# A change to a kernel

A Trainium2 kernel in Tile for eight cores. Each change is traced through the code before it is run; then its result is given, and at the end why.

## The inputs

From the reference program:

~~~python
D_MODEL = 2048
BATCH = 1
SEQ = 512
DEPTH = 1
GRID_W = 64
PLE_DIM = 256
HG_HEADS = 8
HG_DK = 128
HG_DV = 128
HG_W = HG_HEADS * HG_DK
HG_CHUNK = 64
NA_HEADS = 8
NA_HD = 128
NA_W = NA_HEADS * NA_HD
NA_KH = 8
NA_KW = 16
N_IN = 5 * HG_W + 4 * NA_W + 2 * D_MODEL
EPS = 1e-6
NEG = -1e30
F_MIN = 1e-6
kernel_name = "hybrid_hgrn2_natten_gated_encoder"
_SPLITS = [HG_W, 2 * HG_W, 3 * HG_W, 4 * HG_W, 5 * HG_W,
           5 * HG_W + NA_W, 5 * HG_W + 2 * NA_W, 5 * HG_W + 3 * NA_W,
           5 * HG_W + 4 * NA_W, 5 * HG_W + 4 * NA_W + D_MODEL]
_drawn_inputs = setup_float32
def setup_float32(seed: int = 0) -> dict:
    key = jax.random.key(0)
    ks = jax.random.split(key, 16)
    n = jax.random.normal
    f32 = jnp.float32
    return {
        "x": n(ks[0], (BATCH, SEQ, D_MODEL), f32),
        "p": n(ks[1], (DEPTH, BATCH, SEQ, PLE_DIM), f32),
        "norm_g": 1.0 + 0.02 * n(ks[2], (DEPTH, D_MODEL), f32),
        "w_in": n(ks[3], (DEPTH, D_MODEL, N_IN), f32) * D_MODEL ** -0.5,
        "hgrn_lb": n(ks[4], (DEPTH, 2, HG_W), f32),
        "hgrn_onorm": 1.0 + 0.02 * n(ks[5], (DEPTH, HG_DV), f32),
        "na_qnorm": 1.0 + 0.02 * n(ks[6], (DEPTH, NA_HD), f32),
        "na_knorm": 1.0 + 0.02 * n(ks[7], (DEPTH, NA_HD), f32),
        "na_rpb": 0.02 * n(ks[8], (DEPTH, NA_HEADS, 2 * NA_KH - 1, 2 * NA_KW - 1), f32),
        "w_branch_a": n(ks[9], (DEPTH, HG_W, D_MODEL), f32) * HG_W ** -0.5,
        "w_branch_b": n(ks[10], (DEPTH, NA_W, D_MODEL), f32) * NA_W ** -0.5,
        "w_out": n(ks[11], (DEPTH, D_MODEL, D_MODEL), f32) * D_MODEL ** -0.5,
        "ple_norm": 1.0 + 0.02 * n(ks[12], (DEPTH, D_MODEL), f32),
        "w_ple_gate": n(ks[13], (DEPTH, D_MODEL, D_MODEL), f32) * D_MODEL ** -0.5,
        "w_ple": n(ks[14], (DEPTH, PLE_DIM, D_MODEL), f32) * PLE_DIM ** -0.5,
    }
def setup_float32(seed=0):
    import zlib
    import numpy as np
    out = dict(_drawn_inputs(seed))
    spreads = {}
    factors = {'norm_g': 6.518,
     'hgrn_onorm': 24.705,
     'na_qnorm': 8.0,
     'na_knorm': 8.0,
     'na_rpb': 100.382,
     'ple_norm': 200.0,
     'w_ple_gate': 31.584,
     'p': 6.245,
     'w_ple': 6.248}
    for name, (base, spread) in spreads.items():
        noise = np.random.default_rng([zlib.crc32(name.encode()), seed]).standard_normal(out[name].shape)
        drawn = base * np.exp(spread * noise) if base else spread * noise
        out[name] = __import__('jax').numpy.asarray(drawn.astype(out[name].dtype))
    for name, factor in factors.items():
        out[name] = (out[name] * factor).astype(out[name].dtype)
    return out
def setup_inputs():
    return {k: jnp.asarray(v).astype(jnp.bfloat16) for k, v in setup_float32(0).items()}
~~~

## The kernel

This version passes the check below.

~~~python
import heapq
import itertools
import numpy as np
import ml_dtypes
import concourse.bass as bass
from concourse import mybir
BF = mybir.dt.bfloat16
FH = mybir.dt.float16
F32 = mybir.dt.float32
U8 = mybir.dt.uint8
AF = mybir.ActivationFunctionType
ALU = mybir.AluOpType
AX = mybir.AxisListType
ET = mybir.EngineType
ORDERED = {ET.PE, ET.Activation, ET.Pool, ET.SP, ET.DVE}
EPS = 1e-6
FMIN = 1e-6
NEG = -1e30
ALL8 = ("core_a", "core_b", "hbm")
PSCALE = 64.0
SSCALE = 2.0 ** -16
PERM = [8 * (15 - p % 16) + 7 - p // 16 for p in range(128)]
def input_shard_spec():
    return {
        "na_rpb": (None, ALL8, None, None),
        "w_branch_a": (None, None, ALL8),
        "w_branch_b": (None, None, ALL8),
        "w_out": (None, None, ALL8),
        "ple_norm": (None, ALL8),
        "w_ple_gate": (None, None, ALL8),
        "w_ple": (None, None, ALL8),
    }
def view(t, off, dims):
    a = t[:]
    return bass.AP(tensor=a.tensor, offset=a.offset + off, ap=[list(a.ap[0])] + [list(d) for d in dims])
def tables():
    s = np.arange(128)
    lv = np.zeros((128, 7, 128), np.uint8)
    for i in range(7):
        m = 1 << i
        lv[:, i, :] = ((s[:, None] // (2 * m)) == (s[None, :] // (2 * m))) & ((s[:, None] // m) != (s[None, :] // m))
    cm = np.zeros((128, 3, 32, 8), np.float32)
    for n, b in enumerate((0, 1, 3)):
        for q in range(128):
            c = 16 * b + q // 8
            c0 = min(max(c - 8, 0), 48)
            for j in range(32):
                cc = 16 * b - 8 + j
                if not (c0 <= cc < c0 + 16):
                    cm[q, n, j, :] = NEG
    return lv, cm[PERM].reshape(128, 768).astype(ml_dtypes.bfloat16)
def kernel(tc, ins, outs):
    nc = tc.nc
    out = outs[0]
    lvn, cmn = tables()
    lv_d = nc.inline_tensor(lvn.reshape(128, 896), name="lvmask")
    cm_d = nc.inline_tensor(cmn, name="colmask")
    idb_d = nc.inline_tensor(np.eye(128).astype(ml_dtypes.bfloat16), name="idbf")
    rev_d = nc.inline_tensor(np.eye(128)[PERM].astype(ml_dtypes.bfloat16), name="revbf")
    idh_d = nc.inline_tensor(np.eye(128).astype(np.float16), name="idfh")
    w_in = ins["w_in"]
    with (
        tc.sbuf_pool(name="c", bufs=1) as cp,
        tc.sbuf_pool(name="wp", bufs=4) as wp,
        tc.sbuf_pool(name="wk", bufs=2) as wk,
        tc.psum_pool(name="mm", bufs=3) as pmm,
        tc.psum_pool(name="lv", bufs=2) as plv,
        tc.psum_pool(name="ax", bufs=3) as pax,
        tc.tile_pool(name="dr", bufs=1, space=bass.MemoryType.DRAM) as dr,
    ):
        early = tc.sbuf_pool(name="early", bufs=1)
        ep = early.__enter__()
        with tc.manual_schedule(engines=ORDERED):
            nc.scalar.preload_act_table_set("sigmoid_and_others")
            nhalf = cp.tile([128, 4], F32, name="nhalf")
            nc.gpsimd.memset(nhalf[:], -0.5)
            rp = cp.tile([1, 512], BF, name="rp")
            nc.gpsimd.memset(rp[:], 0.0)
            idb = cp.tile([128, 128], BF, name="idb")
            idh = cp.tile([128, 128], FH, name="idh")
            prm = cp.tile([18, 128], BF, name="prm")
            prn = cp.tile([3, 128], BF, name="prn")
            xb = [ep.tile([128, 2048], BF, name=f"xb{b}") for b in range(4)]
            def load_x(b):
                nc.sync.dma_start(out=xb[b][:], in_=ins["x"][0, b * 128:(b + 1) * 128, :])
            zz = ep.tile([128, 128], FH, name="zz")
            nc.vector.memset(zz[:], 0.0)
            load_x(0)
            nc.sync.dma_start(out=idh[:], in_=idh_d[:])
            for b in range(1, 4):
                load_x(b)
            nc.scalar.dma_start(out=prm[0:16, :], in_=ins["norm_g"][0].rearrange("(k p) -> k p", p=128))
            nc.scalar.dma_start(out=prm[16:18, :], in_=ins["ple_norm"][0].rearrange("(k p) -> k p", p=128))
            nc.gpsimd.dma_start(out=prn[0:1, :], in_=ins["hgrn_onorm"][0:1, :])
            nc.gpsimd.dma_start(out=prn[1:2, :], in_=ins["na_qnorm"][0:1, :])
            nc.gpsimd.dma_start(out=prn[2:3, :], in_=ins["na_knorm"][0:1, :])
            nc.gpsimd.dma_start(out=rp[0:1, 16:481], in_=ins["na_rpb"][0].rearrange("h a b -> h (a b)"))
            pid = nc.sync.partition_id()
            def wcol(base, width=128):
                return w_in[0, :, bass.ds(pid * width + base, width)].rearrange("(k p) c -> p k c", p=128)
            wt = {}
            def load_w(nm, base):
                wt[nm] = wp.tile([128, 16, 128], BF, name="w_" + nm, tag="w")
                nc.sync.dma_start(out=wt[nm][:], in_=wcol(base))
            load_w("hf", 2048)
            load_w("hb", 3072)
            rpd = dr.tile([1, 512], BF, name="rpd")
            nc.sync.dma_start(out=rpd[:], in_=rp[:])
            lvm = cp.tile([128, 7, 128], U8, name="lvm")
            cmk = cp.tile([128, 3, 32, 8], BF, name="cmk")
            rev = cp.tile([128, 128], BF, name="rev")
            nc.sync.dma_start(out=lvm[:].rearrange("p a b -> p (a b)"), in_=lv_d[:])
            load_w("hq", 0)
            braw = cp.tile([128, 8, 32], BF, name="braw")
            ra = rpd[:]
            for r_ in range(8):
                nc.sync.dma_start(
                    out=braw[r_ * 16:(r_ + 1) * 16, :, :],
                    in_=bass.AP(tensor=ra.tensor, offset=ra.offset + 8 + 31 * r_, ap=[[1, 16], [31, 8], [1, 32]]))
            nc.sync.dma_start(out=cmk[:].rearrange("p a b c -> p (a b c)"), in_=cm_d[:])
            nc.sync.dma_start(out=rev[:], in_=rev_d[:])
            load_w("nq", 5120)
            load_w("nk", 6144)
            wv = wp.tile([128, 16, 256], BF, name="wv", tag="wm", bufs=3)
            nc.sync.dma_start(out=wv[:, :, 0:128], in_=wcol(1024))
            nc.sync.dma_start(out=wv[:, :, 128:256], in_=wcol(7168))
            ones = cp.tile([128, 128], BF, name="ones")
            nc.gpsimd.memset(ones[:], 1.0)
            epsb = cp.tile([128, 1], F32, name="epsb")
            nc.gpsimd.memset(epsb[:], EPS)
            qn = cp.tile([128, 512], FH, name="qn")
            kn = cp.tile([128, 640], FH, name="kn")
            nc.gpsimd.memset(kn[:, 0:64], 0.0)
            nc.gpsimd.memset(kn[:, 576:640], 0.0)
            vsh = cp.tile([128, 5, 128], FH, name="vsh")
            nc.gpsimd.memset(vsh[0:64, 0, :], 0.0)
            nc.gpsimd.memset(vsh[64:128, 4, :], 0.0)
            prt = cp.tile([128, 21], F32, name="prt")
            pg = cp.tile([128, 3], F32, name="pg")
            ss = cp.tile([128, 4], F32, name="ss")
            rs = cp.tile([128, 4], F32, name="rs")
            xs = [ep.tile([128, 2048], FH, name=f"xs{b}") for b in range(4)]
            sh = cp.tile([128, 4, 2], F32, name="sh")
            hT = [cp.tile([128, 512], FH, name=f"hT{k}") for k in range(16)]
            pp = pax.tile([128, 21], BF, name="pp", tag="ax")
            tps = [None] * 8
            RK = float(np.sqrt(2048.0))
            for k2 in range(8):
                pool, tag = ((pmm, "mm"), (plv, "lv"), (pax, "ax"))[(2, 2, 1, 1, 0, 0, 0, 2)[k2]]
                tps[k2] = pool.tile([128, 2, 512], FH, name="tp", tag=tag)
            def stats(b):
                c = 1120 if b == 3 else 1408
                nc.scalar.activation(xs[b][:, 0:c], xb[b][:, 0:c], AF.Square, accum_out=sh[:, b, 0:1])
                nc.vector.scalar_tensor_tensor(
                    out=xs[b][:, c:2048], in0=xb[b][:, c:2048], scalar=1.0, in1=xb[b][:, c:2048],
                    op0=ALU.mult, op1=ALU.mult, accum_out=sh[:, b, 1:2])
                nc.vector.scalar_tensor_tensor(out=ss[:, b:b + 1], in0=sh[:, b, 0:1], scalar=2048 * EPS, in1=sh[:, b, 1:2],
                                               op0=ALU.add, op1=ALU.add)
                nc.gpsimd.tensor_tensor(out=rs[:, b:b + 1], in0=ss[:, b:b + 1], in1=nhalf[:, 0:1], op=ALU.pow)
            def scale_t(b):
                for u in range(2):
                    us = slice(u * 1024, (u + 1) * 1024)
                    nc.vector.tensor_scalar(out=xs[b][:, us], in0=xb[b][:, us], scalar1=rs[:, b:b + 1], scalar2=RK,
                                            op0=ALU.mult, op1=ALU.mult)
                for k in range(16):
                    nc.tensor.transpose(tps[k // 2][:, k % 2, b * 128:(b + 1) * 128], xs[b][:, k * 128:(k + 1) * 128], idh[:])
            for _ in range(54):
                nc.tensor.transpose(tps[6][:, 1, 384:512], zz[:], zz[:])
            stats(0)
            nc.vector.tensor_copy(idb[:], idh[:])
            nc.tensor.transpose(pp[:, 0:18], prm[:], idb[0:18, 0:18])
            nc.vector.tensor_copy(prt[:, 0:18], pp[:, 0:18])
            stats(1)
            scale_t(0)
            stats(2)
            scale_t(1)
            stats(3)
            scale_t(2)
            scale_t(3)
            for k in range(16):
                if k // 2 in (0, 2, 3, 5, 6):
                    nc.vector.tensor_scalar(out=hT[k][:], in0=tps[k // 2][:, k % 2, :], scalar1=prt[:, k:k + 1], scalar2=None, op0=ALU.mult)
                else:
                    nc.scalar.activation(hT[k][:], tps[k // 2][:, k % 2, :], AF.Copy, scale=prt[:, k:k + 1])
            nc.vector.tensor_scalar(out=pg[:, 0:2], in0=prt[:, 16:18], scalar1=1.0 / PSCALE, scalar2=None, op0=ALU.mult)
        early.__exit__(None, None, None)
        late = tc.sbuf_pool(name="late", bufs=1, reuse_waits="tile")
        lp = late.__enter__()
        OA = cp.tile([128, 8, 512], FH, name="OA")
        OB = cp.tile([128, 8, 512], FH, name="OB")
        YH = [[cp.tile([128, 8, 256], FH, name=f"YH{h}{j}") for j in range(2)] for h in range(2)]
        XH = [[cp.tile([128, 8, 256], FH, name=f"XH{h}{j}") for j in range(2)] for h in range(2)]
        SQ = [cp.tile([128, 8, 4], FH, name=f"SQ{h}") for h in range(2)]
        OU = [lp.tile([128, 8, 256], BF, name=f"OU{b}") for b in range(4)]
        bufs = [OA, OB] + YH[0] + YH[1] + XH[0] + XH[1] + SQ + OU
        with (
            tc.collective(replica_groups=[list(range(8))], shared_outs=[t[:] for t in bufs], sems=len(bufs)) as cc,
            tc.manual_schedule(engines=ORDERED),
        ):
            def gather(i, mine):
                inc = cc.remote_dma_broadcast_einops(bufs[i][:], mine[:], remote_sem=cc.sems[i], repeat="R p f -> S p R f")
                cc.wait_inc(cc.sems[i], inc, acquire=[bufs[i][:]])
            clock = [0.0]
            pending = []
            serial = itertools.count()
            def at(delay, fn):
                heapq.heappush(pending, (clock[0] + delay, next(serial), fn))
            def tick(ns):
                clock[0] += ns
                while pending and pending[0][0] <= clock[0]:
                    heapq.heappop(pending)[2]()
            def drain():
                while pending:
                    t, _, fn = heapq.heappop(pending)
                    clock[0] = max(clock[0], t)
                    fn()
            def col_mm(w, c0=0):
                ps = pmm.tile([128, 512], F32, name="ps", tag="mm")
                for k in range(16):
                    nc.tensor.matmul(ps[:], w[:, k, c0:c0 + 128], hT[k][:], start=k == 0, stop=k == 15)
                    tick(263)
                return ps
            Ft = cp.tile([128, 2, 512], F32, name="Ft")
            Kt = cp.tile([128, 2, 512], FH, name="Kt")
            Qt = cp.tile([128, 2, 512], FH, name="Qt")
            for d, nm in enumerate(("hf", "hb")):
                ps = col_mm(wt[nm])
                nc.scalar.activation(Ft[:, d, :], ps[:], AF.Sigmoid)
                nc.scalar.activation(Kt[:, d, :], ps[:], AF.Sigmoid, scale=-1.0)
                nc.vector.tensor_scalar(out=Ft[:, d, :], in0=Ft[:, d, :], scalar1=FMIN, scalar2=None, op0=ALU.max)
                if d == 1:
                    load_w("hg", 4096)
            kd = cp.tile([128, 512], FH, name="kd")
            Fm = {1: Ft}
            for i in range(1, 8):
                m = 1 << i
                n = 512 // m
                Fm[m] = cp.tile([128, 2, n], F32, name=f"F{m}")
                src = Fm[m // 2]
                nc.gpsimd.tensor_tensor(
                    out=Fm[m][:], in0=view(src, 0, [[2 * n, 2], [2, n]]), in1=view(src, 1, [[2 * n, 2], [2, n]]), op=ALU.mult)
                if i == 1:
                    nc.gpsimd.tensor_tensor(out=kd[:], in0=Kt[:, 0, :], in1=Kt[:, 1, :], op=ALU.add)
            bias = [cp.tile([128, 32, 8], BF, name=f"bias{i}") for i in range(3)]
            pp = pax.tile([128, 3], BF, name="pp", tag="ax")
            nc.tensor.transpose(pp[:], prn[:], idb[0:3, 0:3])
            nc.vector.tensor_copy(prt[:, 18:21], pp[:])
            nc.vector.tensor_scalar(out=pg[:, 2:3], in0=prt[:, 19:20], scalar1=128.0 ** -0.5, scalar2=None, op0=ALU.mult)
            ps = col_mm(wt["hq"])
            load_w("ng", 8192)
            sq_ = cp.tile([128, 512], F32, name="sq_")
            nc.scalar.activation(sq_[:], ps[:], AF.Sigmoid)
            nc.scalar.preload_act_table_set("natural_log_exp_and_others")
            q0 = cp.tile([128, 512], FH, name="q0")
            nc.vector.tensor_tensor(out=q0[:], in0=ps[:], in1=sq_[:], op=ALU.mult)
            nc.vector.tensor_tensor(out=Qt[:, 1, :], in0=q0[:], in1=Ft[:, 0, :], op=ALU.mult)
            nc.vector.tensor_tensor(out=Qt[:, 0, :], in0=q0[:], in1=Ft[:, 1, :], op=ALU.mult)
            A = cp.tile([128, 4, 512], FH, name="A")
            def dblk():
                return view(A, 0, [[640, 4], [1, 128]])
            def diagonal():
                pd = plv.tile([128, 4, 128], F32, name="pd", tag="lv")
                for j in range(4):
                    sl = slice(j * 128, (j + 1) * 128)
                    nc.tensor.matmul(pd[:, j, :], kd[:, sl], q0[:, sl], start=True, stop=True)
                nc.vector.tensor_tensor(out=dblk(), in0=pd[:], in1=view(idh, 0, [[0, 4], [1, 128]]), op=ALU.mult)
                tick(300)
            def level(i):
                m = 1 << i
                nm_ = 512 // m
                if m <= 64:
                    pd = plv.tile([128, 4, 128], F32, name="pd", tag="lv")
                    for j in range(4):
                        for d in range(2):
                            o = m * (1 - d)
                            dims = [[2 * m, 64 // m], [1, m]]
                            nc.tensor.matmul(view(pd, 128 * j + o, dims), Kt[:, d, j * 128:(j + 1) * 128],
                                             view(Qt, 512 * (1 - d) + 128 * j + o, dims), start=True, stop=True)
                elif m == 128:
                    pd = plv.tile([128, 4, 128], F32, name="pd", tag="lv")
                    for n_, (s_, t_) in enumerate(((0, 1), (1, 0), (2, 3), (3, 2))):
                        d = 0 if s_ < t_ else 1
                        nc.tensor.matmul(pd[:, n_, :], Kt[:, d, s_ * 128:(s_ + 1) * 128],
                                         Qt[:, 1 - d, t_ * 128:(t_ + 1) * 128], start=True, stop=True)
                else:
                    for d in range(2):
                        pd = plv.tile([128, 2, 256], F32, name="pd2", tag="lv")
                        for s2 in range(2):
                            s_ = 2 * d + s2
                            t0 = 256 * (1 - d)
                            nc.tensor.matmul(pd[:, s2, :], Kt[:, d, s_ * 128:(s_ + 1) * 128],
                                             Qt[:, 1 - d, t0:t0 + 256], start=True, stop=True)
                        nc.scalar.copy(A[:, 2 * d:2 * d + 2, 256 * (1 - d):256 * (1 - d) + 256], pd[:])
                if m < 256:
                    F = Fm[m]
                    dq = [[2 * m, nm_ // 2], [1, m]]
                    db = [[2, nm_ // 2], [0, m]]
                    kf = view(Kt, 0, dq)
                    kb = view(Kt, 512 + m, dq)
                    qv = view(Qt, 0, [[512 + m, 2]] + dq)
                    nc.gpsimd.tensor_tensor(out=kf, in0=kf, in1=view(F, 1, db), op=ALU.mult)
                    nc.vector.tensor_tensor(out=qv, in0=qv, in1=view(F, nm_ + 1, [[-(nm_ + 1), 2]] + db), op=ALU.mult)
                    nc.vector.tensor_tensor(out=kb, in0=kb, in1=view(F, nm_, db), op=ALU.mult)
                if m <= 64:
                    nc.vector.copy_predicated(dblk(), view(lvm, 128 * i, [[0, 4], [1, 128]]), pd[:])
                elif m == 128:
                    nc.scalar.copy(view(A, 128, [[1280, 2], [384, 2], [1, 128]]),
                                   pd[:].rearrange("p (a b) t -> p a b t", a=2))
                clock[0] += 400
                if i < 8:
                    at(2000, lambda: level(i + 1))
                else:
                    at(1000, try_hg)
            st = {}
            def try_hg():
                if "V" in st:
                    hg_out()
                else:
                    at(500, try_hg)
            at(1500, diagonal)
            at(2900, lambda: level(0))
            def rstd(ps, then):
                sq = wk.tile([128, 512], BF, name="sq", tag="sq")
                nc.scalar.activation(sq[:], ps[:], AF.Square)
                def fin():
                    p2 = pax.tile([128, 512], F32, name="p2", tag="ax")
                    nc.tensor.matmul(p2[:], ones[:], sq[:], start=True, stop=True)
                    r = wk.tile([128, 512], F32, name="rstd", tag="rstd")
                    nc.scalar.activation(r[:], p2[:], AF.Ln, scale=1.0 / 128, bias=epsb[:])
                    nc.scalar.activation(r[:], r[:], AF.Exp, scale=-0.5)
                    tick(263)
                    at(1500, lambda: then(r))
                at(750, fin)
            def normed(ps, dst, gcol, then=None):
                def fin(r):
                    nc.vector.scalar_tensor_tensor(
                        out=dst.rearrange("p (c r) -> p c r", r=8), in0=ps[:].rearrange("p (r c) -> p c r", c=64), scalar=gcol,
                        in1=r[:].rearrange("p (r c) -> p c r", c=64), op0=ALU.mult, op1=ALU.mult)
                    if then:
                        at(900, then)
                return fin
            P = cp.tile([128, 4, 256], FH, name="P")
            PT = cp.tile([128, 4, 2, 128], FH, name="PT")
            mx = cp.tile([128, 4], F32, name="mx")
            l_ = cp.tile([128, 4], F32, name="l_")
            rl = cp.tile([128, 4], F32, name="rl")
            def scores(pb):
                s_ps = pax.tile([128, 2, 256], F32, name="s_ps", tag="ax")
                for bb in range(2):
                    b = pb * 2 + bb
                    bi = bias[(0, 1, 1, 2)[b]]
                    nc.tensor.matmul(s_ps[:, bb, :], qn[:, b * 128:(b + 1) * 128], kn[:, b * 128:b * 128 + 256], start=True, stop=False)
                    nc.tensor.matmul(s_ps[:, bb, :], rev[:], bi[:].rearrange("p c r -> p (c r)"), start=False, stop=True)
                tick(520)
                nc.vector.tensor_reduce(out=mx[:, 2 * pb:2 * pb + 2], in_=s_ps[:], axis=AX.X, op=ALU.max, negate=True)
                for bb in range(2):
                    b = pb * 2 + bb
                    nc.scalar.activation(P[:, b, :], s_ps[:, bb, :], AF.Exp, bias=mx[:, b:b + 1], accum_out=l_[:, b:b + 1])
                at(2000, lambda: soft(pb))
                if pb == 0:
                    at(1500, lambda: scores(1))
            def soft(pb):
                nc.vector.reciprocal(rl[:, 2 * pb:2 * pb + 2], l_[:, 2 * pb:2 * pb + 2])
                for bb in range(2):
                    b = pb * 2 + bb
                    nc.vector.tensor_scalar(out=P[:, b, :], in0=P[:, b, :], scalar1=rl[:, b:b + 1], scalar2=None, op0=ALU.mult)
                at(900, lambda: p_t(pb))
            def p_t(pb):
                pt = pax.tile([128, 2, 2, 128], FH, name="pt", tag="ax")
                for bb in range(2):
                    for h in range(2):
                        nc.tensor.transpose(pt[:, bb, h, :], P[:, pb * 2 + bb, h * 128:(h + 1) * 128], idh[:])
                nc.scalar.copy(PT[:, 2 * pb:2 * pb + 2], pt[:])
                tick(264)
            for nm, dst, gcol, then in (("nq", qn[:], pg[:, 2:3], None), ("nk", kn[:, 64:576], prt[:, 20:21], lambda: scores(0))):
                ps = col_mm(wt[nm])
                rstd(ps, normed(ps, dst, gcol, then))
                if nm == "nq":
                    for i in range(3):
                        nc.vector.tensor_tensor(out=bias[i][:], in0=braw[:].rearrange("p r c -> p c r"), in1=cmk[:, i, :, :], op=ALU.add)
                    wm = [wp.tile([128, 16, 256], BF, name=f"w_m{i}", tag="wm", bufs=3) for i in range(2)]
                    nc.sync.dma_start(out=wm[0][:], in_=wcol(9216, 256))
                    wa = wp.tile([128, 8, 256], BF, name="wa", tag="w")
                    nc.sync.dma_start(out=wa[:], in_=ins["w_branch_a"][0].rearrange("(k p) c -> p k c", p=128))
                else:
                    nc.sync.dma_start(out=wm[1][:], in_=wcol(11264, 256))
                    wb = wp.tile([128, 8, 256], BF, name="wb", tag="w")
                    nc.sync.dma_start(out=wb[:], in_=ins["w_branch_b"][0].rearrange("(k p) c -> p k c", p=128))
            wl = cp.tile([128, 2, 256], BF, name="wl")
            pb_ = cp.tile([128, 4, 256], BF, name="pb_")
            xc = cp.tile([128, 4, 256], BF, name="xc")
            nc.sync.dma_start(out=xc[:], in_=ins["x"][0, :, bass.ds(pid * 256, 256)].rearrange("(b p) c -> p b c", p=128))
            nc.sync.dma_start(out=pb_[:], in_=ins["p"][0, 0].rearrange("(b p) c -> p b c", p=128))
            nc.sync.dma_start(out=wl[:], in_=ins["w_ple"][0].rearrange("(k p) c -> p k c", p=128))
            V = cp.tile([128, 4, 128], FH, name="V")
            nvN = cp.tile([128, 4, 128], FH, name="nvN")
            vd = dr.tile([640, 128], FH, name="vd")
            va = vd[:]
            for jp in range(2):
                ps = pmm.tile([128, 2, 256], F32, name="psv", tag="mm")
                for jj in range(2):
                    j = jp * 2 + jj
                    for k in range(16):
                        nc.tensor.matmul(ps[:, jj, :], hT[k][:, j * 128:(j + 1) * 128], wv[:, k, :], start=k == 0, stop=k == 15)
                        tick(132)
                nc.scalar.copy(nvN[:, jp * 2:jp * 2 + 2, :], ps[:, :, 128:256])
                nc.scalar.copy(V[:, jp * 2:jp * 2 + 2, :], ps[:, :, 0:128])
                for rr in range(2):
                    nc.sync.dma_start(
                        out=bass.AP(tensor=va.tensor, offset=va.offset + (64 + 4 * jp + rr) * 128, ap=[[1024, 64], [256, 2], [1, 128]]),
                        in_=nvN[rr * 64:(rr + 1) * 64, 2 * jp:2 * jp + 2, :])
            nc.sync.dma_start(out=vsh[:, 1:4, :], in_=vd[128:512, :].rearrange("(j p) d -> p j d", p=128))
            nc.sync.dma_start(out=vsh[64:128, 0, :], in_=vd[64:128, :])
            nc.sync.dma_start(out=vsh[0:64, 4, :], in_=vd[512:576, :])
            wo = wp.tile([128, 16, 256], BF, name="wo", tag="wm", bufs=3)
            nc.sync.dma_start(out=wo[:], in_=ins["w_out"][0].rearrange("(k p) c -> p k c", p=128))
            obm = cp.tile([128, 512], FH, name="obm")
            oam = cp.tile([128, 512], FH, name="oam")
            obs = lp.tile([128, 512], F32, name="obs")
            def pv():
                obp = pax.tile([128, 512], F32, name="obp", tag="ax")
                for b in range(4):
                    for h in range(2):
                        nc.tensor.matmul(obp[:, b * 128:(b + 1) * 128], vsh[:, b + h, :], PT[:, b, h, :], start=h == 0, stop=h == 1)
                nc.vector.tensor_copy(obs[:], obp[:])
                st["obs"] = True
                tick(530)
            at(6000, pv)
            def hg_out():
                op = pax.tile([128, 512], F32, name="op", tag="ax")
                for s_ in range(4):
                    nc.tensor.matmul(op[:], V[:, s_, :], A[:, s_, :], start=s_ == 0, stop=s_ == 3)
                tick(1050)
                def fin(r):
                    on = lp.tile([128, 512], F32, name="on")
                    nc.vector.scalar_tensor_tensor(out=on[:], in0=op[:], scalar=prt[:, 18:19], in1=r[:], op0=ALU.mult, op1=ALU.mult)
                    st["on"] = on
                rstd(op, fin)
            st["V"] = True
            def silu_gate(nm):
                ps = col_mm(wt[nm])
                return ps
            def silu_fin(nm, ps):
                sg = wk.tile([128, 512], F32, name="sg", tag="rstd")
                nc.scalar.activation(sg[:], ps[:], AF.Sigmoid)
                g = lp.tile([128, 512], F32, name="g_" + nm)
                nc.vector.tensor_tensor(out=g[:], in0=ps[:], in1=sg[:], op=ALU.mult)
                return g
            psa = silu_gate("hg")
            psb = silu_gate("ng")
            drain()
            nc.scalar.preload_act_table_set("sigmoid_and_others")
            g = silu_fin("hg", psa)
            nc.vector.tensor_tensor(out=oam[:], in0=st["on"][:], in1=g[:], op=ALU.mult)
            gather(0, oam)
            g = silu_fin("ng", psb)
            nc.vector.tensor_tensor(
                out=obm[:].rearrange("p (r c) -> p r c", c=64), in0=obs[:].rearrange("p (c r) -> p r c", r=8),
                in1=g[:].rearrange("p (r c) -> p r c", c=64), op=ALU.mult)
            gather(1, obm)
            pT = cp.tile([128, 2, 512], BF, name="pT")
            pw = lp.tile([128, 4, 256], F32, name="pw")
            def ple(kk):
                tp = pax.tile([128, 512], BF, name="tpp", tag="ax")
                for b in range(4):
                    nc.tensor.transpose(tp[:, b * 128:(b + 1) * 128], pb_[:, b, kk * 128:(kk + 1) * 128], idb[:])
                nc.vector.tensor_copy(pT[:, kk, :], tp[:])
            def ple2(b2):
                ps = pax.tile([128, 2, 256], F32, name="pwp", tag="ax")
                for bb in range(2):
                    b = b2 * 2 + bb
                    for kk in range(2):
                        nc.tensor.matmul(ps[:, bb, :], pT[:, kk, b * 128:(b + 1) * 128], wl[:, kk, :], start=kk == 0, stop=kk == 1)
                nc.vector.tensor_copy(pw[:, b2 * 2:b2 * 2 + 2, :], ps[:])
            at(4000, lambda: ple(0))
            at(5000, lambda: ple(1))
            at(7000, lambda: ple2(0))
            at(9000, lambda: ple2(1))
            sm = [[None, None], [None, None]]
            for i in range(2):
                for j in range(2):
                    ps = col_mm(wm[i], j * 128)
                    sm[i][j] = lp.tile([128, 512], FH, name=f"sm{i}{j}")
                    nc.scalar.activation(sm[i][j][:], ps[:], AF.Sigmoid)
                if i == 0:
                    wg = wp.tile([128, 16, 256], BF, name="wg", tag="wm", bufs=3)
                    nc.sync.dma_start(out=wg[:], in_=ins["w_ple_gate"][0].rearrange("(k p) c -> p k c", p=128))
            drain()
            for h in range(2):
                hs = slice(h * 256, (h + 1) * 256)
                for j in range(2):
                    tt = []
                    for i, (w, O) in enumerate(((wa, OA), (wb, OB))):
                        py = (pax, pmm)[i].tile([128, 256], F32, name="py", tag=("ax", "mm")[i])
                        for r_ in range(8):
                            nc.tensor.matmul(py[:], w[:, r_, j * 128:(j + 1) * 128], O[:, r_, hs], start=r_ == 0, stop=r_ == 7)
                        t1 = wk.tile([128, 256], F32, name="t1", tag=f"t{i}")
                        nc.vector.tensor_tensor(out=t1[:], in0=py[:], in1=sm[i][j][:, hs], op=ALU.mult)
                        tt.append(t1)
                    ym = wk.tile([128, 256], FH, name="ym", tag="ym")
                    nc.vector.tensor_tensor(out=ym[:], in0=tt[0][:], in1=tt[1][:], op=ALU.add)
                    gather(2 + 2 * h + j, ym)
            KS = list(range(0, 16, 2)) + list(range(1, 16, 2))
            xt = [None, None]
            x2h = [wk.tile([128, 2, 256], FH, name="x2h", tag="x2h") for h in range(2)]
            sqx = [wk.tile([128, 2, 256], BF, name="sqx", tag="sqx") for h in range(2)]
            r2 = [wk.tile([128, 2], F32, name="r2", tag="r2") for h in range(2)]
            def ssq_out(h):
                psq = pax.tile([128, 2], F32, name="psq", tag="ax")
                for tb in range(2):
                    for j in range(2):
                        nc.tensor.matmul(psq[:, tb:tb + 1], sqx[h][:, j, tb * 128:(tb + 1) * 128], ones[:, 0:1], start=j == 0, stop=j == 1)
                sm_ = wk.tile([128, 4], FH, name="sm_", tag="sm_")
                nc.vector.tensor_scalar(out=sm_[:, 0:2], in0=psq[:], scalar1=SSCALE, scalar2=None, op0=ALU.mult)
                nc.vector.scalar_tensor_tensor(out=sm_[:, 2:4], in0=psq[:], scalar=SSCALE, in1=sm_[:, 0:2],
                                               op0=ALU.mult, op1=ALU.subtract)
                gather(10 + h, sm_)
                xt[h] = plv.tile([128, 2, 256], FH, name="xt", tag="lv")
                for tb in range(2):
                    for j in range(2):
                        nc.tensor.transpose(xt[h][:, tb, j * 128:(j + 1) * 128], x2h[h][:, j, tb * 128:(tb + 1) * 128], idh[:])
            def rs2(h):
                s2 = wk.tile([128, 2], F32, name="s2", tag="s2")
                nc.vector.tensor_reduce(out=s2[:], in_=SQ[h][:].rearrange("p r (l t) -> p t r l", t=2), axis=AX.XY, op=ALU.add)
                nc.vector.tensor_scalar(out=s2[:], in0=s2[:], scalar1=1.0 / (2048 * PSCALE * PSCALE * SSCALE), scalar2=EPS / (PSCALE * PSCALE),
                                        op0=ALU.mult, op1=ALU.add)
                nc.gpsimd.tensor_tensor(out=r2[h][:], in0=s2[:], in1=nhalf[:, 0:2], op=ALU.pow)
            for h in range(2):
                for j in range(2):
                    cs = slice(j * 128, (j + 1) * 128)
                    px = pmm.tile([128, 256], F32, name="px", tag="mm")
                    for n_, k in enumerate(KS):
                        nc.tensor.matmul(px[:], wo[:, k, cs], YH[h][k % 2][:, k // 2, :], start=n_ == 0, stop=n_ == 15)
                        if n_ == 0:
                            for tb in range(2):
                                nc.tensor.matmul(px[:, tb * 128:(tb + 1) * 128], xc[:, 2 * h + tb, cs], idb[:], start=False, stop=False)
                        if n_ == 9 and h == 1 and j == 0:
                            ssq_out(0)
                    xm = wk.tile([128, 256], FH, name="xm", tag="xm")
                    nc.scalar.activation(xm[:], px[:], AF.Copy, scale=pg[:, j:j + 1])
                    gather(6 + 2 * h + j, xm)
                    nc.vector.tensor_copy(x2h[h][:, j, :], px[:])
                    nc.vector.tensor_tensor(out=sqx[h][:, j, :], in0=x2h[h][:, j, :], in1=x2h[h][:, j, :], op=ALU.mult)
            for h in range(2):
                for tb in range(2):
                    b = 2 * h + tb
                    pz = pmm.tile([128, 256], F32, name="pz", tag="mm")
                    for n_, k in enumerate(KS):
                        nc.tensor.matmul(pz[:], XH[h][k % 2][:, k // 2, tb * 128:(tb + 1) * 128], wg[:, k, :], start=n_ == 0, stop=n_ == 15)
                        if n_ == 8 and b == 0:
                            ssq_out(1)
                            rs2(0)
                        if n_ == 8 and b == 2:
                            rs2(1)
                    gz = wk.tile([128, 256], F32, name="gz", tag="t0")
                    nc.scalar.activation(gz[:], pz[:], AF.Sigmoid, scale=r2[h][:, tb:tb + 1])
                    t3 = wk.tile([128, 256], F32, name="t3", tag="t1")
                    nc.vector.tensor_tensor(out=t3[:], in0=gz[:], in1=pw[:, b, :], op=ALU.mult)
                    om = wk.tile([128, 256], BF, name="om", tag="om")
                    nc.vector.tensor_tensor(out=om[:], in0=t3[:], in1=xt[h][:, tb, :], op=ALU.add)
                    gather(12 + b, om)
                    nc.sync.dma_start(out=out[0, b * 128:(b + 1) * 128, :].rearrange("p (r c) -> p r c", r=8), in_=OU[b][:])
        late.__exit__(None, None, None)
~~~

## The check

Each version is built for the chip and then run in the instruction-level simulator with its race detector on. The run must end, and the outputs must be finite and agree with the reference within bounds. A version can fail by a data race, a semaphore race, a deadlock, NaN or inf, wrong values, a read of memory that it has not written, or a refusal by the build. The simulator fills memory that was never written with NaN and refuses most reads of bytes that still belong to an earlier tile. Tile gives a tile its slot at its first write; tiles of one tag take their slots in the order in which the code first writes them, while other ready work may be reordered; a deadlock over slots is found when the kernel is built.

## Change 1, to the kernel above

~~~diff
--- before.py
+++ after.py
@@ -148,12 +148,13 @@
             for k2 in range(8):
                 pool, tag = ((pmm, "mm"), (plv, "lv"), (pax, "ax"))[(2, 2, 1, 1, 0, 0, 0, 2)[k2]]
                 tps[k2] = pool.tile([128, 2, 512], FH, name="tp", tag=tag)
-            def stats(b):
+            def square(b):
                 c = 1120 if b == 3 else 1408
                 nc.scalar.activation(xs[b][:, 0:c], xb[b][:, 0:c], AF.Square, accum_out=sh[:, b, 0:1])
                 nc.vector.scalar_tensor_tensor(
                     out=xs[b][:, c:2048], in0=xb[b][:, c:2048], scalar=1.0, in1=xb[b][:, c:2048],
                     op0=ALU.mult, op1=ALU.mult, accum_out=sh[:, b, 1:2])
+            def rsqrt(b):
                 nc.vector.scalar_tensor_tensor(out=ss[:, b:b + 1], in0=sh[:, b, 0:1], scalar=2048 * EPS, in1=sh[:, b, 1:2],
                                                op0=ALU.add, op1=ALU.add)
                 nc.gpsimd.tensor_tensor(out=rs[:, b:b + 1], in0=ss[:, b:b + 1], in1=nhalf[:, 0:1], op=ALU.pow)
@@ -164,19 +165,28 @@
                                             op0=ALU.mult, op1=ALU.mult)
                 for k in range(16):
                     nc.tensor.transpose(tps[k // 2][:, k % 2, b * 128:(b + 1) * 128], xs[b][:, k * 128:(k + 1) * 128], idh[:])
-            for _ in range(54):
-                nc.tensor.transpose(tps[6][:, 1, 384:512], zz[:], zz[:])
-            stats(0)
+            def busy(n):
+                for _ in range(n):
+                    nc.tensor.transpose(tps[6][:, 1, 384:512], zz[:], zz[:])
+            busy(56)
+            square(0)
+            rsqrt(0)
+            square(1)
+            scale_t(0)
+            busy(7)
+            rsqrt(1)
+            square(2)
             nc.vector.tensor_copy(idb[:], idh[:])
             nc.tensor.transpose(pp[:, 0:18], prm[:], idb[0:18, 0:18])
+            scale_t(1)
+            busy(7)
+            rsqrt(2)
+            square(3)
+            scale_t(2)
+            busy(4)
+            rsqrt(3)
+            scale_t(3)
             nc.vector.tensor_copy(prt[:, 0:18], pp[:, 0:18])
-            stats(1)
-            scale_t(0)
-            stats(2)
-            scale_t(1)
-            stats(3)
-            scale_t(2)
-            scale_t(3)
             for k in range(16):
                 if k // 2 in (0, 2, 3, 5, 6):
                     nc.vector.tensor_scalar(out=hT[k][:], in0=tps[k // 2][:, k % 2, :], scalar1=prt[:, k:k + 1], scalar2=None, op0=ALU.mult)
@@ -364,7 +374,7 @@
                 for bb in range(2):
                     b = pb * 2 + bb
                     nc.vector.tensor_scalar(out=P[:, b, :], in0=P[:, b, :], scalar1=rl[:, b:b + 1], scalar2=None, op0=ALU.mult)
-                at(900, lambda: p_t(pb))
+                at(2200, lambda: p_t(pb))
             def p_t(pb):
                 pt = pax.tile([128, 2, 2, 128], FH, name="pt", tag="ax")
                 for bb in range(2):
~~~

### Trace

Step 1. The diff, hunk by hunk.
- Hunk 1 splits `stats(b)` into `square(b)`, which writes `xs[b]` as scratch and `sh[:, b, :]`, and `rsqrt(b)`, which writes `ss` and `rs`.
- Hunk 2 wraps the dummy transposes in `busy(n)`, with target `tps[6][:, 1, 384:512]`, tag "mm". The calls are 56, 7, 7 and 4.
- Hunk 2 also reorders the preamble. The copy to `idb` and the transpose into `pp` (pool `pax`, tag "ax") move after `scale_t(0)`. The copy `prt[:, 0:18]` from `pp` moves after `scale_t(3)`.
- Hunk 3 raises the delay of `p_t` from 900 to 2200 in trace-time units. It touches `pt` (tag "ax"), `PT` and `P`.

Step 2. Does each `square`/`rsqrt`/`scale_t` set still have its operands? For b = 0 the order is `square(0)`, `rsqrt(0)`, `square(1)`, `scale_t(0)`. `sh[:, 0, 0:1]` comes from ScalarE's `accum_out` and `sh[:, 0, 1:2]` from VectorE's; both precede the read in `rsqrt(0)`. `rs[:, 0:1]` precedes `scalar1=rs[:, b:b + 1]`. For b = 1 it is `square(1)`, `rsqrt(1)`, `scale_t(1)`; for b = 2, `square(2)`, `rsqrt(2)`, `scale_t(2)`; for b = 3, `square(3)`, `rsqrt(3)`, `scale_t(3)`. `xs[b]` is squares scratch first and is overwritten by both halves `u` of the scaling before the transposes read it. All these tiles are Tile's, so the cross-engine waits are generated. The operands are those of the old body, so no new engine rule arises.

Step 3. Can the extra `busy` calls spoil real transposes? `tps[6]` holds k = 12 and k = 13, and `[:, 1, 384:512]` is the block of k = 13, b = 3. `scale_t(0)` writes columns 0:128 of that half, `scale_t(1)` 128:256, `scale_t(2)` 256:384. The dummy zeros fall on none of them. The last dummy run, `busy(4)`, precedes `scale_t(3)` on the TensorE queue, and `scale_t(3)` overwrites 384:512. The Trainium skill's PSUM page says a 2-byte transpose clears the bank's bits, not its data, and always overwrites; 128 elements pair evenly from an aligned start. The earlier blocks keep their data. `zz` was filled by `nc.vector.memset(zz[:], 0.0)`. This place is sound.

Step 4. Which PSUM slots are taken, and when? Pool sizes are `mm` 3, `lv` 2, `ax` 3, eight banks in all. The selector `(2, 2, 1, 1, 0, 0, 0, 2)[k2]` gives:
- "ax": `tps[0]`, `tps[1]`, `tps[7]`, three tiles;
- "lv": `tps[2]`, `tps[3]`, two tiles;
- "mm": `tps[4]`, `tps[5]`, `tps[6]`, three tiles.
Each is 2 x 512 x 2 = 2048 bytes, one bank. `pp` is also tag "ax", so that tag has four tiles for three slots. In "mm", `tps[6]` is written first by `busy(56)`, then `tps[4]` and `tps[5]`; three tiles for three slots, no pressure.

Step 5. How did the old order fit four "ax" tiles into three slots? A tile takes its slot at its first write. There, `nc.tensor.transpose(pp[:, 0:18], ...)` was the first "ax" write, and `nc.vector.tensor_copy(prt[:, 0:18], pp[:, 0:18])`, the last access of that `pp`, followed without needing any `tps`. `scale_t(0)` then wrote `tps[0]` (k = 0), `tps[1]` (k = 2) and `tps[7]` (k = 14); the first two took the free slots and the third took the one that `pp` released.

Step 6. What is the order of first "ax" writes now? `busy(56)` touches only `tps[6]`. Then `scale_t(0)` runs k = 0 to 15:
- k = 0 writes `tps[0]`, slot one;
- k = 2 writes `tps[1]`, slot two;
- k = 14 writes `tps[7]`, slot three.
Only after that, and after `busy(7)`, does the code transpose `prm` into `pp`. This is the fourth first write of the tag, with all three slots taken. It must wait until `tps[0]`, `tps[1]` or `tps[7]` is released.

Step 7. Who releases those three? Their last readers are in the `hT` loop: `hT[0]` to `hT[3]` for `tps[0]` and `tps[1]`, `hT[14]` and `hT[15]` for `tps[7]`. For k // 2 = 0 it is the `tensor_scalar` with `scalar1=prt[:, k:k + 1]`; for 1 and 7 it is `nc.scalar.activation(hT[k][:], ..., AF.Copy, scale=prt[:, k:k + 1])`. Every one reads `prt[:, 0:18]`, written only by `nc.vector.tensor_copy(prt[:, 0:18], pp[:, 0:18])`, which reads `pp`. The cycle is: `pp` transpose waits for a `tps` release, the release waits for `hT`, `hT` waits for `prt`, `prt` waits for the `pp` transpose.

Step 8. Is there a way round the cycle? The releases also need `scale_t(1)` to `scale_t(3)`, since the `hT` reads cover all 512 columns. Those transposes stand behind the `pp` transpose on TensorE, and the block is `tc.manual_schedule(engines=ORDERED)` with `ET.PE` in the set, so the order stays as written. Even with free reordering, the data chain through `prt` alone closes the cycle. `pp` cannot overtake `tps[7]`, because tiles of one tag are first written in the code's order. No other pool can serve it, because the tile is requested with `pax` and "ax". The early `pax.tile(...)` call for `pp` reserves nothing.

Step 9. Is the late `p_t` harmful? `pv` reads `PT`. Counting from the end of the `nk` matmuls: `rstd`'s `fin` at about 750, the normalisation near 2500, `scores(0)` near 3400, `scores(1)` near 5400, `soft(1)` near 8000, so `p_t(1)` near 10200. The V matmuls alone tick 64 x 132 = 8448, and `at(6000, pv)` adds 6000, so `pv` is traced near 14450 or later. `PT` is still written before it is read.

Step 10. Forecast. The arithmetic and the dummy transposes hold, and the later delay holds. The single fault is the slot cycle over tag "ax": `pp` wants a fourth slot while the three holders depend on `pp` through `prt`. It does not depend on timing, and it is met while the kernel is built, before any simulated read. The build should report a deadlock.

Verdict before the run: it deadlocks (chance of passing: 3 in 100).

### Result

The version deadlocked.

~~~text
concourse.bass_interp.DeadlockException: Deadlock detected!
Tile pp_213 (needed by I-314, InstMatmult from kernel.py::180) is waiting for a slot of tag 'ax' of pool 'ax' (bufs=3); all of that tag's slots are held by tp_214, tp_215, tp_221.
Tile w_nk_172 (needed by I-173, InstDMACopy from kernel.py::104) is waiting for a slot of tag 'w' of pool 'wp' (bufs=4); all of that tag's slots are held by w_hb_149, w_hf_147, w_hq_157, w_nq_170.
If the tiles on a line above must be live at the same time, raise bufs= for their tag or give some of them another tag.
Core 0, ins I-175, InstDMACopy from kernel.py::125 deadlocked waiting for instruction I-173, InstDMACopy from kernel.py::104 to start in instruction I-175
Core 0, ins I-176, InstDMACopy from kernel.py::126 deadlocked waiting for instruction I-175, InstDMACopy from kernel.py::125 to start in instruction I-176
Core 0, ins I-317, InstMatmult from kernel.py::167 deadlocked waiting for instruction I-314, InstMatmult from kernel.py::180 to start in instruction I-317
Core 0, ins I-318, InstMatmult from kernel.py::167 deadlocked waiting for instruction I-317, InstMatmult from kernel.py::167 to start in instruction I-318
Core 0, ins I-319, InstMatmult from kernel.py::167 deadlocked waiting for instruction I-318, InstMatmult from kernel.py::167 to start in instruction I-319
Core 0, ins I-324, InstMatmult from kernel.py::167 deadlocked waiting for instruction I-323, InstMatmult from kernels/tile_own_2
~~~

## Trying a fix

Steps 6 and 7 found this cycle: pp_213 is needed by I-314 at line 180, and tp_214, tp_215 and tp_221, which are `tps[0]`, `tps[1]` and `tps[7]`, hold the three "ax" slots. The w_nk_172 line follows from it, since `hT` never arrives. `pp` must be written and read before `scale_t(0)`.

~~~diff
--- before.py
+++ after.py
@@ -173,10 +173,11 @@
             rsqrt(0)
             square(1)
+            nc.vector.tensor_copy(idb[:], idh[:])
+            nc.tensor.transpose(pp[:, 0:18], prm[:], idb[0:18, 0:18])
+            nc.vector.tensor_copy(prt[:, 0:18], pp[:, 0:18])
             scale_t(0)
             busy(7)
             rsqrt(1)
             square(2)
-            nc.vector.tensor_copy(idb[:], idh[:])
-            nc.tensor.transpose(pp[:, 0:18], prm[:], idb[0:18, 0:18])
             scale_t(1)
             busy(7)
@@ -187,5 +188,4 @@
             rsqrt(3)
             scale_t(3)
-            nc.vector.tensor_copy(prt[:, 0:18], pp[:, 0:18])
             for k in range(16):
                 if k // 2 in (0, 2, 3, 5, 6):
~~~

`pp` becomes the first "ax" tile written, and its only reader follows without needing any `tps`. `tps[0]` and `tps[1]` take the free slots and `tps[7]` takes the one that `pp` gives back. The split statistics, the dummy transposes and the later `p_t` stay. The remaining risk is a fault that the deadlock hid, such as the new delay of `p_t`; by the clock `p_t(1)` still comes well before `pv`, so that risk is small. Chance of passing: 93 in 100.

The patched version passed the check.

The run confirms that the cycle is gone with the later `p_t` in place; no run tested that delay alone, and the patched version was not run on a chip. The patch cures the fault for the check. It gives up the late place of the `pp` transpose and the `prt` copy. "must be written and read before `scale_t(0)`" is too strong: by the slot rule it is enough that `pp` is first written before `tps[7]` is, at k = 14, and that its reader does not wait for that write. Another place is right after `rsqrt(0)`.

## Why change 1 failed

The deciding rule, that a tile takes its slot at its first write and that tiles of one tag are first written in code order, is stated with the check. Before the change the same count of four tiles for three slots was harmless: `pp` was written first, and its only reader, the `prt` copy, needed no `tps`, so a slot was free again before the last of the three was written.

On a chip. The build stops while the instructions are being ordered, so no program exists and nothing reaches a chip.

The trace in hindsight. The cause and the form of failure were both right. Steps 4 to 8 decided it, and they hold.

Recounted: 64 x 132 = 8448, and 8448 + 6000 = 14448, against "near 14450". The "near 10200" for `p_t(1)` is an estimate that leaves out some ticks of the callbacks, with ample room before `pv`.

Step 9 could not be run in the failing version, since its build stopped first. The patched version passes with the `p_t` hunk unchanged, which settles that doubt for the simulator, and likewise steps 2 and 3, though no run tested them alone. The 'w' line was not foreseen, but it follows from the same stall.

To carry over. When a change moves the first write of a tile past other tiles of its tag, count the slots in the new first-write order, and check that at least one holder can be freed without the waiting tile: its release must need neither data that passes through that tile nor an instruction kept in order behind that tile's first write.
